# A change to a kernel

A Trainium2 kernel in Tile. Each change is traced through the code before it is run; then its result is given, and at the end why.

## The inputs

From the reference program:

~~~python
D_MODEL = 1024
BATCH = 1
SEQ = 512
DEPTH = 2
D_MIX = D_MODEL
GLA_HEADS = 4
GLA_DK = 64
GLA_DV = 128
GLA_WIDTH = GLA_HEADS * GLA_DV
GLA_KEY_WIDTH = GLA_HEADS * GLA_DK
GLA_GATE_RANK = 16
GLA_GATE_TEMP = 16.0
GLA_CHUNK = 64
MLA_HEADS = 4
MLA_NOPE = 128
MLA_ROPE = 64
MLA_QK = MLA_NOPE + MLA_ROPE
MLA_DV = 128
MLA_WIDTH = MLA_HEADS * MLA_DV
MLA_Q_RANK = 256
MLA_KV_RANK = 128
ROPE_THETA = 10000.0
Q_BLOCK = 128
EPS = 1e-6
IN_SPLITS = (GLA_KEY_WIDTH, GLA_KEY_WIDTH, GLA_WIDTH, GLA_GATE_RANK, GLA_WIDTH,
             MLA_Q_RANK, MLA_KV_RANK, MLA_ROPE, MLA_WIDTH)
D_IN = sum(IN_SPLITS)
DEPTH_2 = 1
HEAD_DIM = 64
DIL_GROUPS = ((128, 1), (512, 4), (2048, 16))
N_GROUPS = 3
HEADS_PER_GROUP = 4
N_ATTN_HEADS = N_GROUPS * HEADS_PER_GROUP
ATTN_W = N_ATTN_HEADS * HEAD_DIM
ATTN_OUT_W = HEADS_PER_GROUP * HEAD_DIM
BLK = 128
SGU_CHUNK = 128
SGU_GROUPS = 4
SGU_W = 512
SGU_GROUP_W = SGU_W // SGU_GROUPS
N_BRANCH = 2
MEM_LEN = 256
MEM_HEADS = 4
def setup_inputs(seed=0):
    out = dict(first_inputs(seed))
    for name, value in second_inputs(seed + 1).items():
        if name != "x":
            out[name + "_2"] = value
    return out
def setup_inputs(seed=0):
    import zlib
    import numpy as np
    out = dict(_drawn_inputs(seed))
    spreads = {}
    factors = {'b_gla_gate': 8.0,
     'gla_norm_g': 4.099,
     'mla_q_norm_g': 8.0,
     'mla_kv_norm_g': 8.0,
     'q_head_g': 8.0,
     'k_head_g': 8.0,
     'g_mix_2': 6.139,
     'b_gate_2': 3.853,
     'g_sgu_2': 8.0,
     'g_cross_2': 8.0,
     'g_mem_2': 8.0,
     'g_ffn_2': 11.857}
    for name, (base, spread) in spreads.items():
        noise = np.random.default_rng([zlib.crc32(name.encode()), seed]).standard_normal(out[name].shape)
        drawn = base * np.exp(spread * noise) if base else spread * noise
        out[name] = __import__('jax').numpy.asarray(drawn.astype(out[name].dtype))
    for name, factor in factors.items():
        out[name] = (out[name] * factor).astype(out[name].dtype)
    return out
~~~

## The kernel

This version passes the check below. Parts that the changes do not touch are left out, as marked.

~~~python
import math
from contextlib import ExitStack
import numpy as np
import concourse.bass as bass
import concourse.tile as tile
from concourse import mybir
from concourse._compat import with_exitstack
F32 = mybir.dt.float32
F32R = mybir.dt.float32r
I32 = mybir.dt.int32
AF = mybir.ActivationFunctionType
ALU = mybir.AluOpType
AX = mybir.AxisListType.X
PSUM = bass.MemoryType.PSUM
P = 128
T = 512
NT = T // P
D = 1024
KD = D // P
DEPTH = 2
EPS = 1e-6
NEG = -1.0e30
GLA_H, GLA_DK, GLA_DV, CH = 4, 64, 128, 64
MLA_H, NOPE, ROPE, MLA_DV = 4, 128, 64, 128
QK = NOPE + ROPE
Q_RANK, KV_RANK, LR = 256, 128, 16
A_W = Q_RANK + KV_RANK + ROPE + LR
GROUPS = ((128, 1), (512, 4), (2048, 16))
ATTN_W = 768
SGU_W = 512
MEM = 256
D_FF = 2816
FH = 11
UNIT = 2048
GC = {}
# ... lines 36 to 40 left out
N_GC = _c
ROW_W = Q_RANK + KV_RANK + 2 * QK
TWO_PI = 2.0 * math.pi
def _pi_parts():
    parts, rest = [], TWO_PI
    for bits in (5, 8, 8):
        e = math.floor(math.log2(rest))
        q = 2.0 ** (e - bits + 1)
        v = math.floor(rest / q) * q
        parts.append(v)
        rest -= v
    parts.append(float(np.float32(rest)))
    return parts
class Weights:
    def __init__(self, k, wts, sizes):
        self.k, self.wts, self.sizes = k, wts, sizes
        self.off = [0]
        for s in sizes:
            self.off.append(self.off[-1] + P * s)
        self.done = {}
        self.n = 0
        self.used = 0
    def ahead(self, upto):
        k, nc = self.k, self.k.nc
        while self.n <= min(upto, len(self.sizes) - 1):
            i, s = self.n, self.sizes[self.n]
            src = self.wts[self.off[i]:self.off[i + 1]].rearrange("(p c) -> p c", p=P)
            hi = k.whi.tile([P, UNIT], F32R, tag="whi", name=f"whi{i}")
            lo = k.wlo.tile([P, UNIT], F32R, tag="wlo", name=f"wlo{i}")
            h = (s // 2 + 7) // 8 * 8
            for a, b in ((0, h), (h, s)):
                raw = k.wraw.tile([P, UNIT // 2], F32, tag="wraw", name=f"wraw{i}_{a}")
# ... lines 73 to 80 left out
    def get(self, n, cols, ahead=1):
        self.ahead(self.used + n - 1 + ahead)
        out = []
        for i in range(self.used, self.used + n):
            hi, lo = self.done.pop(i)
            s = self.sizes[i]
            out.append(tuple(t[:, :s].rearrange("p (k c) -> p k c", c=cols) for t in (hi, lo)))
        self.used += n
        return out
class Fill:
    def __init__(self):
        self.g, self.due, self.n = [], [], 0
    def add(self, gen):
        self.g.append(gen)
    def later(self, d, fn):
        self.due.append((self.n + d, fn))
    def __call__(self, n=1):
# ... lines 98 to 109 left out
    def flush(self):
        while self.g or self.due:
            self()
class Layer:
    def __init__(self):
        self.fill = Fill()
        self.rqs, self.gexp, self.state = [], {}, None
        self.o, self.th, self.parts, self.ready, self.lat = {}, {}, {}, set(), {}
        self.scored = False
        self.oz = []
class K:
    def __init__(self, ctx, tc, I, out, sizes):
        self.ctx, self.tc, self.nc, self.I, self.out = ctx, tc, tc.nc, I, out
        pool = lambda n, b, **kw: ctx.enter_context(tc.tile_pool(name=n, bufs=b, **kw))
# ... lines 124 to 131 left out
        self.smp = pool("sm", 32)
        self.ps = {"z": pool("psz", 2, space=PSUM), "tr": pool("pst", 2, space=PSUM),
                   "s": pool("pss", 3, space=PSUM), "o": pool("pso", 1, space=PSUM)}
        self.W = Weights(self, I["wts"], sizes)
        self.uid = 0
    def name(self, p):
        self.uid += 1
        return f"{p}{self.uid}"
    def psum(self, kind, shape=(P, T)):
        return self.ps[kind].tile(list(shape), F32, tag=kind, name=self.name("ps" + kind))
    def ubig(self, shape=(P, 4, T), dt=F32):
        return self.up.tile(list(shape), dt, tag="u", name=self.name("u"))
    def big(self, shape=(P, 4, T), dt=F32):
        return self.bigp.tile(list(shape), dt, tag="big", name=self.name("big"))
    def t2(self, shape=(P, T), dt=F32):
        return self.t2p.tile(list(shape), dt, tag="t2", name=self.name("t2_"))
    def t1(self, shape=(P, 256), dt=F32):
        return self.t1p.tile(list(shape), dt, tag="t1", name=self.name("t1_"))
    def sm(self, n):
        return self.smp.tile([P, n], F32, tag="sm", name=self.name("sm"))
    def const(self, name, shape, src, dt=F32, eng=None):
        t = self.cst.tile(list(shape), dt, name=name)
        (eng or self.nc.gpsimd).dma_start(t[:], src)
        return t
    def mm3(self, out, lhsT, rhs, start, stop):
        mm = self.nc.tensor.matmul
        mm(out, lhsT[0], rhs[0], start=start, stop=False)
        mm(out, lhsT[0], rhs[1], start=False, stop=False)
        mm(out, lhsT[1], rhs[0], start=False, stop=stop)
    def split(self, hi, lo, src):
        self.nc.scalar.copy(hi, src)
        self.nc.vector.tensor_tensor(lo, src, hi.bitcast(F32), ALU.subtract)
    def transpose(self, out, in_, n=P):
        self.nc.tensor.transpose(out, in_, self.ident[0:n, 0:n])
    def rsqrt(self, out, a):
        n = a.shape[1]
        self.nc.gpsimd.tensor_tensor(out, a, self.mhalf[:, 0:n], ALU.pow)
    def rows(self, l):
        self.row = self.lay.tile([P, ROW_W], F32, name=f"rows{l}", tag="rows")
        self.nc.gpsimd.dma_start(self.row[:], self.I["rows"][l:l + 1, :].partition_broadcast(P))
        self.wgu = self.lay.tile([LR + 1, 256], F32, name=f"wgu{l}", tag="wgu")
        self.nc.gpsimd.dma_start(self.wgu[:], self.I["wgu"][l])
    def constants(self):
        nc, I, cst = self.nc, self.I, self.cst
        self.mhalf = cst.tile([P, 8], F32, name="mhalf")
        nc.vector.memset(self.mhalf[:], -0.5)
        nc.scalar.activation(self.sm(8)[:], self.mhalf[:], AF.Exp)
        x = [self.big(), self.big()]
        self.x = [x[k // 4][:, k % 4, :] for k in range(KD)]
        for k in range(KD):
            (nc.gpsimd if k else nc.sync).dma_start(self.x[k], self.xsrc[k * P:(k + 1) * P, :])
            if k == 5:
                self.rows(0)
            if k == 0:
                self.gcol = self.const("gcol", [P, N_GC], I["gcol"], eng=nc.sync)
        c = self.const("c128", [P, 5 * P + 2 + 32], I["c128"])
        self.ident = c[:, 0:P]
        self.u_cum = c[:, P:2 * P]
        self.u_suf = c[:, 2 * P:3 * P]
        self.cmask = c[:, 3 * P:4 * P]
        self.ones = c[:, 4 * P:5 * P]
        self.chi = c[:, 5 * P:5 * P + 2]
        self.ifr = c[:, 5 * P + 2:5 * P + 34]
        self.amask = self.const("amask", [P, P], I["amask"], I32)
        self.posi = self.const("posi", [P, NT], I["pos"], I32)
        self.bg05 = cst.tile([P, 16], F32, name="bg05")
        nc.vector.tensor_scalar(self.bg05[:], self.gcol[:, GC["bgate"]:GC["bgate"] + 16], 0.5,
                                None, ALU.mult)
    def rope_tables(self):
        nc, cst = self.nc, self.cst
        posf = self.sm(NT)
        nc.vector.tensor_copy(posf[:], self.posi[:])
        self.cos = self.lay.tile([P, NT, ROPE], F32, name="cos")
        self.sin = self.lay.tile([P, NT, ROPE], F32, name="sin")
        ang = self.t2([P, NT, 32])
        for t in range(NT):
            nc.vector.tensor_scalar(ang[:, t, :], self.ifr, posf[:, t:t + 1], None, ALU.mult)
        magic = 1.5 * 2.0 ** 23
        for dst, turn, shift in ((self.sin, 0.0, 0.0), (self.cos, 0.25, 0.5 * math.pi)):
            kk = self.t2([P, NT, 32])
            r = self.t2([P, NT, 32])
            nc.vector.tensor_scalar(kk[:], ang[:], 1.0 / TWO_PI, turn, ALU.mult, ALU.add)
            nc.vector.tensor_scalar(kk[:], kk[:], magic, None, ALU.add)
            nc.vector.tensor_scalar(kk[:], kk[:], -magic, None, ALU.add)
            src = ang
            for part in _pi_parts():
                nc.vector.scalar_tensor_tensor(r[:], kk[:], -part, src[:], ALU.mult, ALU.add)
                src = r
            lim = 3.1415925
            nc.vector.tensor_scalar(r[:], r[:], shift, lim, ALU.add, ALU.min)
            nc.vector.tensor_scalar(r[:], r[:], -lim, None, ALU.max)
            nc.scalar.activation(dst[:, :, 32:ROPE], r[:], AF.Sin)
            nc.vector.tensor_scalar(dst[:, :, 0:32], dst[:, :, 32:ROPE],
                                    1.0 if dst is self.cos else -1.0, None, ALU.mult)
    def load_x(self, src, tiles, eng):
        out = [tiles[k // 4][:, k % 4, :] for k in range(KD)]
        for k in range(KD):
            eng.dma_start(out[k], src[k * P:(k + 1) * P, :])
        return out
    def new_u(self):
        self.uh = [self.ubig(dt=F32R), self.ubig(dt=F32R)]
        self.ul = [self.ubig(dt=F32R), self.ubig(dt=F32R)]
        self.sq = self.t2()
    def u_chunk(self, k, x, gain):
        nc = self.nc
        if k == 0:
            self.new_u()
        g = self.gcol[:, GC[gain] + k:GC[gain] + k + 1]
        hi, lo = self.uh[k // 4][:, k % 4, :], self.ul[k // 4][:, k % 4, :]
        nc.scalar.activation(hi, x, AF.Identity, scale=g)
# ... lines 242 to 248 left out
    def u(self, k, cols):
        return (self.uh[k // 4][:, k % 4, cols], self.ul[k // 4][:, k % 4, cols])
    def r_cols(self, sq=None, nt=NT):
        nc = self.nc
        sq = self.sq if sq is None else sq
        ps = self.psum("tr")
        for t in range(nt):
            nc.tensor.matmul(ps[:, t:t + 1], sq[:, t * P:(t + 1) * P], self.ones[:, 0:1],
                             start=True, stop=True)
        a, r = self.sm(nt), self.sm(nt)
        nc.vector.tensor_scalar(a[:], ps[:, 0:nt], 1.0 / D, EPS, ALU.mult, ALU.add)
        self.rsqrt(r[:], a[:])
        return a, r
    def r_bcast(self, r, dst, nt=NT):
        nc = self.nc
        ps = self.psum("s")
        for t in range(nt):
            nc.tensor.matmul(ps[:, t * P:(t + 1) * P], r[:, t:t + 1].to_broadcast([P, P]),
                             self.ident, start=True, stop=True)
        nc.scalar.copy(dst, ps[:, 0:nt * P])
    def tok_proj(self, t_cols, units, n):
        z = self.psum("z")
        k = 0
        for hi, lo in units:
            for j in range(hi.shape[1]):
                self.mm3(z[:, 0:n], self.u(k, t_cols), (hi[:, j, :], lo[:, j, :]),
                         k == 0, k == KD - 1)
                k += 1
        return z
    def first_proj(self, n, gain):
        x = self.x
        zs = [self.psum(kind) for kind in "ssso"]
# ... lines 281 to 291 left out
        return zs
    def feat_proj(self, unit, cols, rhs, n=T, kind="z"):
        z = self.psum(kind)
        hi, lo = unit
        nk = len(rhs)
        for j in range(nk):
            self.mm3(z[:, 0:n], (hi[:, j, cols], lo[:, j, cols]), rhs[j], j == 0, j == nk - 1)
        return z
    def to_feat(self, src, dsth, dstl, t, gain=None):
        n = dsth.shape[1]
        ps = self.psum("tr", (P, 4, P))
        for c in range(n):
            self.transpose(ps[:, c, :], src[:, c * P:(c + 1) * P])
        ts = slice(t * P, (t + 1) * P)
        hi, lo = dsth[:, :, ts], dstl[:, :, ts]
        if gain is None:
            self.split(hi, lo, ps[:, 0:n, :])
        else:
            self.nc.scalar.activation(hi, ps[:, 0:n, :], AF.Identity, scale=gain)
            self.nc.vector.scalar_tensor_tensor(lo, ps[:, 0:n, :], gain, hi.bitcast(F32),
                                                ALU.mult, ALU.subtract)
    def post_a(self, L, t, z):
# ... lines 314 to 327 left out
        L.lat[t] = lr, z, rc
    def post_b(self, L, t):
        nc = self.nc
        lr, z, rc = L.lat[t]
        cn = self.t2()
        nc.vector.scalar_tensor_tensor(cn[:, 0:256], z[:, 0:256], rc[:, 0:1], L.g_q,
                                       ALU.mult, ALU.mult)
        nc.vector.scalar_tensor_tensor(cn[:, 256:384], z[:, 256:384], rc[:, 1:2], L.g_kv,
                                       ALU.mult, ALU.mult)
        L.lat[t] = lr, cn
    def post_c(self, L, t):
        nc = self.nc
        lr, cn = L.lat.pop(t)
        pst = self.psum("tr")
        self.transpose(pst[0:LR, 0:P], lr[:])
        nc.vector.tensor_copy(L.lrT[0:LR, t * P:(t + 1) * P], pst[0:LR, 0:P])
        self.to_feat(cn, L.ch, L.cl, t)
    def decays(self, L):
        nc = self.nc
        ex = self.big([P, NT, 256])
        for t in range(NT):
            ps = self.psum("s")
            nc.tensor.matmul(ps[:, 0:256], L.lrT[:, t * P:(t + 1) * P], L.wgu[:],
                             start=True, stop=True)
            nc.vector.tensor_scalar(L.la[:, t, :], ps[:, 0:256], 0.0, None, ALU.min)
            nc.vector.scalar_tensor_tensor(ex[:, t, :], L.la[:, t, :], 2.0, ps[:, 0:256],
                                           ALU.mult, ALU.subtract)
            nc.scalar.activation(ex[:, t, :], ex[:, t, :], AF.Exp)
        nc.scalar.activation(ex[:], ex[:], AF.Ln, bias=1.0)
        nc.vector.tensor_tensor(L.la[:], L.la[:], ex[:], ALU.subtract)
    def chunk_decays(self, L):
        nc = self.nc
        ps = self.psum("s", (P, 2, 2 * NT))
        for t in range(NT):
            for c in range(2):
                nc.tensor.matmul(ps[:, c, 2 * t:2 * t + 2], L.la[:, t, c * P:(c + 1) * P],
                                 self.chi, start=True, stop=True)
        L.dec = self.lay.tile([P, 2, 2 * NT], F32, tag="dec", name=self.name("dec"))
        nc.scalar.activation(L.dec[:], ps[:], AF.Exp)
    def queries(self, L, wq, t):
        nc = self.nc
        ts = slice(t * P, (t + 1) * P)
        qn, qp = self.t2((P, 4, P)), self.t1((P, 4, ROPE))
        sq_ = self.sm(4)
        junk = self.t1((P, QK))
        for b in range(2):
            z = self.psum("s")
            for k in range(2):
                bs = slice(b * 384, b * 384 + 384)
                self.mm3(z[:, 0:384], (L.ch[:, k, ts], L.cl[:, k, ts]),
                         (wq[0][:, k, bs], wq[1][:, k, bs]), k == 0, k == 1)
            zv = z[:, 0:384].rearrange("p (h d) -> p h d", h=2)
            hs = slice(2 * b, 2 * b + 2)
            nc.vector.tensor_tensor(qp[:, hs, :], zv[:, :, NOPE:QK],
                                    L.gqk[:, None, NOPE:QK].to_broadcast([P, 2, ROPE]), ALU.mult)
            nc.vector.tensor_tensor(qn[:, hs, :], zv[:, :, 0:NOPE],
                                    L.gqk[:, None, 0:NOPE].to_broadcast([P, 2, NOPE]), ALU.mult)
            for i in range(2):
                nc.scalar.activation(junk[:], zv[:, i, :], AF.Square,
                                     accum_out=sq_[:, 2 * b + i:2 * b + i + 1])
        nc.vector.tensor_scalar(sq_[:], sq_[:], QK * EPS, None, ALU.add)
        rs = self.lay.tile([P, 4], F32, tag="rqs", name=self.name("rqs"), bufs=4)
        self.rsqrt(rs[:], sq_[:])
        L.rqs.append(rs)
        qr = self.t1((P, 4, ROPE))
        self.rope(nc.gpsimd, qr, qp, slice(t, t + 1), 4)
        def nope():
            pq = self.psum("tr", (P, 4, P))
            for h in range(4):
                self.transpose(pq[:, h, :], qn[:, h, :])
            nc.scalar.copy(L.qT[:, :, ts], pq[:])
        def roped():
            pr = self.psum("tr", (P, 4, P))
            for b in range(2):
                self.transpose(pr[:, b, :], qr[:, 2 * b:2 * b + 2, :].rearrange("p h d -> p (h d)"))
            nc.scalar.copy(L.rT[:, 0:2, ts], pr[:, 0:2, :])
        L.fill.later(1, nope)
        L.fill.later(2, roped)
    def keys(self, L, wkv, t):
        nc = self.nc
# ... lines 408 to 411 left out
        for b in range(2):
            z = self.psum("s")
            self.mm3(z[:], (L.ch[:, 2, ts], L.cl[:, 2, ts]),
                     (wkv[0][:, b, :], wkv[1][:, b, :]), True, True)
            zv = z.rearrange("p (h d) -> p h d", h=2)
            sq = self.t1((P, 2, P))
# ... lines 418 to 427 left out
        def scaled():
            for b in range(2):
                nc.vector.tensor_tensor(kn[:, 2 * b:2 * b + 2, :], zk[b][:, :, 0:NOPE],
                                        rk[:, 2 * b:2 * b + 2, None].to_broadcast([P, 2, NOPE]),
                                        ALU.mult)
        def turn():
            pk = self.psum("tr", (P, 4, P))
            for h in range(4):
                self.transpose(pk[:, h, :], kn[:, h, :])
            nc.vector.tensor_copy(L.kT[:, :, ts], pk[:])
            pr = self.psum("tr", (P, 4, P))
            for b in range(2):
                self.transpose(pr[:, b, :], kr[:, 2 * b:2 * b + 2, :].rearrange("p h d -> p (h d)"))
            nc.scalar.copy(L.rT[:, 2:4, ts], pr[:, 0:2, :])
        L.fill.later(1, scaled)
        L.fill.later(2, turn)
    def gla_decay(self, L, t):
        nc = self.nc
        psb = self.psum("s")
        nc.tensor.matmul(psb[:, 0:256], self.u_cum, L.la[:, t, :], start=True, stop=True)
        nc.tensor.matmul(psb[:, 256:512], self.u_suf, L.la[:, t, :], start=True, stop=True)
        e = self.lay.tile([P, 3, 256], F32, tag="gexp", name=self.name("gexp"))
        nc.scalar.activation(e[:, 0, :], psb[:, 0:256], AF.Exp)
        nc.scalar.activation(e[:, 1, :], psb[:, 0:256], AF.Exp, scale=-1.0)
        nc.scalar.activation(e[:, 2, :], psb[:, 256:512], AF.Exp)
        L.gexp[t] = e
    def gla_qk(self, L, t, z):
        nc = self.nc
        e, r = L.gexp.pop(t), L.r
        q_ = self.t2()
        ke = self.lay.tile([P, 256], F32, tag="ke", name=self.name("ke"), bufs=2)
        nc.vector.scalar_tensor_tensor(q_[:, 0:256], z[:, 0:256], L.r8[:, t:t + 1], e[:, 0, :],
                                       ALU.mult, ALU.mult)
        nc.vector.scalar_tensor_tensor(q_[:, 256:512], z[:, 256:512], r[:, t:t + 1], e[:, 1, :],
                                       ALU.mult, ALU.mult)
        nc.vector.scalar_tensor_tensor(ke[:], z[:, 256:512], r[:, t:t + 1], e[:, 2, :],
                                       ALU.mult, ALU.mult)
        L.fill.later(1, lambda: self.gla_turn(L, t, q_, ke))
    def gla_turn(self, L, t, q_, ke):
        nc = self.nc
        pst = self.psum("tr", (P, 4, P))
        for c in range(4):
            self.transpose(pst[:, c, :], q_[:, c * P:(c + 1) * P])
        qkT = self.lay.tile([P, 4, P], F32, tag="qkT", name=self.name("qkT"), bufs=2)
        nc.scalar.copy(qkT[:], pst[:])
        st = [L.state, None]
        last = t == NT - 1
        pus = [self.psum("tr", (P, 2, P)) for _ in range(1 if last else 2)]
        for i in range(2):
            for c, pu in enumerate(pus):
                cs = slice(CH * c, CH * c + CH)
                for par in range(2):
                    h = 2 * i + par
                    nc.tensor.matmul(pu[64 * par:64 * par + 64, i, :],
                                     ke[cs, h * 64:(h + 1) * 64], L.v[cs, t, h * P:(h + 1) * P],
                                     start=True, stop=True)
        for c, pu in enumerate(pus):
            n = 2 * t + c
            new = self.lay.tile([P, 2, P], F32, tag="state", name=self.name("st"), bufs=3)
            if L.state is None:
                nc.vector.tensor_copy(new[:], pu[:])
            else:
                for pr in range(2):
                    nc.vector.scalar_tensor_tensor(new[:, pr, :], L.state[:, pr, :],
                                                   L.dec[:, pr, n:n + 1], pu[:, pr, :],
                                                   ALU.mult, ALU.add)
            L.state = new
            if c == 0:
                st[1] = new
        L.fill.later(1, lambda: self.gla_scores(L, t, qkT, st))
    def gla_scores(self, L, t, qkT, st):
        nc = self.nc
        pas = [self.psum("s", (P, 4, P)) for _ in range(2)]
        for i in range(2):
            for par in range(2):
                b = slice(64 * par, 64 * par + 64)
                nc.tensor.matmul(pas[par][:, i, :], qkT[b, 2 + i, :], qkT[b, i, :],
                                 start=True, stop=True)
        for par in range(2):
            nc.vector.copy_predicated(self.AT[:, par::2, :],
                                      self.amask[:, None, :].to_broadcast([P, 2, P]),
                                      pas[par][:, 0:2, :])
        L.fill.later(1, lambda: self.gla_out(L, t, qkT, st))
    def gla_out(self, L, t, qkT, st):
        nc = self.nc
        po = [self.psum("s", (P, 4, P)), self.psum("s", (P, 4, P))]
        css = [slice(CH * c, CH * c + CH) for c in range(2)]
        for i in range(2):
            for par in range(2):
# ... lines 517 to 526 left out
        og = self.lay.tile([P, 4, P], F32, tag="o", name=self.name("og"), bufs=4)
# ... lines 528 to 533 left out
        def normed():
            for par in range(2):
                nc.vector.tensor_tensor(og[:, par::2, :], po[par][:, 0:2, :],
                                        r4[:, 2 * par:2 * par + 2, None].to_broadcast([P, 2, P]),
                                        ALU.mult)
            L.o["g", t] = og
            self.gated(L, "g", t)
# ... lines 541 to 566 left out
    def mla_turn(self, L, t, h, p):
        nc = self.nc
        pt = self.psum("tr", (P, 4, P))
        for j in range(t + 1):
            self.transpose(pt[:, j, :], p[:, j * P:(j + 1) * P])
        pT = self.t2((P, 4, P))
        if h % 2:
            nc.vector.tensor_copy(pT[:, 0:t + 1, :], pt[:, 0:t + 1, :])
        else:
            nc.scalar.copy(pT[:, 0:t + 1, :], pt[:, 0:t + 1, :])
        return pT
    def mla_values(self, L, t, h, pT, den):
# ... lines 579 to 581 left out
        for j in range(t + 1):
            nc.tensor.matmul(L.po[:, h, :], pT[:, j, :], L.vm[:, j, h * P:(h + 1) * P],
                             start=j == 0, stop=j == t)
        if h == MLA_H - 1:
            rd = self.sm(4)
            nc.vector.reciprocal(rd[:], den[:])
            om = self.lay.tile([P, 4, P], F32, tag="o", name=self.name("om"), bufs=4)
# ... lines 589 to 592 left out
    def attention(self, L):
        its = [(t, hp) for t in range(NT) for hp in range(2)]
        p, pT = {}, {}
        for i in range(len(its) + 2):
# ... lines 597 to 607 left out
            if i == len(its) - 1:
                L.scored = True
                L.parts["m"] = self.big(dt=F32R), self.big(dt=F32R)
                for t in range(NT):
                    self.to_out(L, "m", t)
            L.fill()
    def gate(self, L, kind, t, z):
        nc = self.nc
        th = self.t2()
        nc.scalar.activation(th[:], z[:], AF.Tanh, scale=L.rh[:, t:t + 1])
        nc.vector.scalar_tensor_tensor(th[:], th[:], 1.0, z[:], ALU.add, ALU.mult)
        L.th[kind, t] = th
        self.gated(L, kind, t)
    def gated(self, L, kind, t):
        if (kind, t) not in L.th or (kind, t) not in L.o:
            return
        o = L.o[kind, t].rearrange("p h v -> p (h v)")
        self.nc.vector.scalar_tensor_tensor(o, o, L.rh[:, t:t + 1], L.th.pop((kind, t))[:],
                                            ALU.mult, ALU.mult)
        L.ready.add((kind, t))
        self.to_out(L, kind, t)
    def to_out(self, L, kind, t):
        if (kind, t) not in L.ready or (kind == "m" and not L.scored):
            return
        if kind not in L.parts:
            L.parts[kind] = self.big(dt=F32R), self.big(dt=F32R)
        oh, ol = L.parts[kind]
        L.ready.discard((kind, t))
        o = L.o.pop((kind, t)).rearrange("p h v -> p (h v)")
        L.fill.later(1, lambda: self.to_feat(o, oh, ol, t, L.gain[kind]))
    def tok_fill(self, n, evac, before=None):
        units = self.W.get(2, n)
        for t in range(NT):
            if before is not None:
                before(t)
            z = self.psum("z")
            for half, (hi, lo) in enumerate(units):
                for j in range(4):
                    k = 4 * half + j
                    self.mm3(z[:, 0:n], self.u(k, slice(t * P, (t + 1) * P)),
                             (hi[:, j, :], lo[:, j, :]), k == 0, k == KD - 1)
                if half:
                    evac(t, z)
                yield
    def out_fill(self, L):
        (unit,) = self.W.get(1, T)
        oh, ol = L.parts["g"]
        for m in range(4):
            z = self.psum("zzss"[m])
            cols = slice(m * P, (m + 1) * P)
            for j in range(4):
                self.mm3(z[:], (unit[0][:, j, cols], unit[1][:, j, cols]),
                         (oh[:, j, :], ol[:, j, :]), j == 0, False)
            L.oz.append(z)
            yield
    def layer(self, l):
        nc, W = self.nc, self.W
        L = Layer()
# ... lines 666 to 668 left out
        row, L.wgu = self.row, self.wgu
        L.g_q, L.g_kv = row[:, 0:256], row[:, 256:384]
        gq, gk = row[:, 384:576], row[:, 576:768]
        L.gain = {"g": self.gcol[:, GC["gla"] + l:GC["gla"] + l + 1], "m": None}
        L.ch, L.cl = self.big([P, 3, T], F32R), self.big([P, 3, T], F32R)
        L.kpe = self.lay.tile([P, NT, ROPE], F32, tag="kpe", name=self.name("kpe"))
        L.kpr = self.lay.tile([P, NT, ROPE], F32, tag="kpr", name=self.name("kpr"))
        L.la = self.lay.tile([P, NT, 256], F32, tag="la", name=self.name("la"))
        L.lrT = self.t2([LR + 1, T])
        nc.vector.memset(L.lrT[:], 1.0)
        L.skp = self.sm(NT)
        fill = L.fill
        def roots():
            a, L.r = self.r_cols()
            L.ea = self.sm(NT)
            nc.vector.tensor_scalar(L.ea[:], a[:], EPS, None, ALU.mult)
        vfill = self.tok_fill(T, lambda t, z: nc.scalar.mul(L.v[:, t, :], z[:], L.r[:, t:t + 1]))
        if l == 0:
            zs = self.first_proj(A_W, "n0")
            roots()
            for t in range(NT):
                self.post_a(L, t, zs[t])
            self.rope_tables()
            L.v = self.big()
            fill.add(vfill)
            fill(2)
            for t in range(NT):
                self.post_b(L, t)
                if t:
                    fill()
                    self.post_c(L, t - 1)
            fill()
            self.post_c(L, NT - 1)
        else:
            units = W.get(2, A_W)
            chunks = [(hi[:, j, :], lo[:, j, :]) for hi, lo in units for j in range(4)]
            zs = [self.psum(kind) for kind in "ssso"]
            def latent(t, ks):
                for k in ks:
                    self.mm3(zs[t][:, 0:A_W], self.u(k, tsl[t]), chunks[k], k == 0, k == KD - 1)
# ... lines 709 to 730 left out
        L.r8, L.rh = self.sm(NT), self.sm(NT)
        nc.vector.tensor_scalar(L.r8[:], L.r[:], GLA_DK ** -0.5, None, ALU.mult)
        nc.vector.tensor_scalar(L.rh[:], L.r[:], 0.5, None, ALU.mult)
        L.gqk = self.lay.tile([P, QK], F32, name=f"gqk{l}", tag="gqk")
        nc.vector.tensor_tensor(L.gqk[:, 0:NOPE], gq[:, 0:NOPE], gk[:, 0:NOPE], ALU.mult)
        nc.vector.tensor_copy(L.gqk[:, NOPE:QK], gq[:, NOPE:QK])
        L.qT, L.rT = self.big(), self.big()
# ... lines 738 to 741 left out
        nc.gpsimd.tensor_tensor(kg[:], L.kpe[:], gk[:, None, NOPE:QK].to_broadcast([P, NT, ROPE]),
                                ALU.mult)
        self.rope(nc.gpsimd, L.kpr, kg, slice(0, NT), NT)
        fill()
        for t in range(1, NT):
            self.queries(L, wq, t)
            fill()
        L.kT, L.vm = self.big(), self.big()
        (wkv,) = W.get(1, T, ahead=0)
        self.chunk_decays(L)
        fill.add(self.tok_fill(T, lambda t, z: self.gla_qk(L, t, z),
                               lambda t: self.gla_decay(L, t)))
        fill.add(self.tok_fill(T, lambda t, z: self.gate(L, "g", t, z)))
        fill.add(self.tok_fill(T, lambda t, z: self.gate(L, "m", t, z)))
        for t in range(NT):
            self.keys(L, wkv, t)
            fill(4 if t == NT - 1 else 1)
        self.attention(L)
        self.output(L, ("n1", "mix")[l], l)
    def output(self, L, gain, l):
        nc, W, fill = self.nc, self.W, L.fill
        xn = self.dram.tile([D, T], F32, name=f"x{l}")
        xs = {}
        def load(k):
            if k < KD:
                xs[k] = self.t2()
                nc.sync.dma_start(xs[k][:], self.xsrc[k * P:(k + 1) * P, :])
        def done(k, z):
            self.add_x(xs[k][:], z)
            self.u_chunk(k, xs[k][:], gain)
            nc.sync.dma_start(xn[k * P:(k + 1) * P, :], xs[k][:])
            load(k + 2)
# ... lines 774 to 776 left out
        load(1)
        (oh, ol), (ph, pl) = L.parts["g"], L.parts["m"]
        (unit,) = W.get(1, T)
        for m in range(4):
# ... lines 781 to 786 left out
        units = W.get(2, T)
        rhs = [(x[:, j, :], y[:, j, :]) for x, y in ((oh, ol), (ph, pl)) for j in range(4)]
        for m in range(4):
            cols = slice(m * P, (m + 1) * P)
# ... lines 791 to 797 left out
    def add_x(self, x, z):
        self.nc.vector.tensor_tensor(x, z[:], x, ALU.add)
    def rope(self, eng, dst, src, ts, n):
        a = self.t1((P, n, ROPE))
        h = ROPE // 2
        cc, sn = (x[:, ts, :].to_broadcast([P, n, ROPE]) for x in (self.cos, self.sin))
        eng.tensor_tensor(a[:], src[:], cc, ALU.mult)
        eng.tensor_tensor(dst[:, :, 0:h], src[:, :, h:ROPE], sn[:, :, 0:h], ALU.mult)
        eng.tensor_tensor(dst[:, :, h:ROPE], src[:, :, 0:h], sn[:, :, h:ROPE], ALU.mult)
        eng.tensor_tensor(dst[:], dst[:], a[:], ALU.add)
    def memory(self):
        nc = self.nc
        mh, ml = self.big([P, KD, MEM], F32R), self.big([P, KD, MEM], F32R)
        sq = self.mxp.tile([P, MEM], F32, name="sqmem")
# ... lines 812 to 824 left out
    def feat_fill(self, cols, rhs, evac):
        (unit,) = self.W.get(1, cols)
        for c in range(cols // P):
            z = self.psum("z")
            cs = slice(c * P, (c + 1) * P)
            for k in range(KD):
                self.mm3(z[:], (unit[0][:, k, cs], unit[1][:, k, cs]), rhs[k],
                         k == 0, k == KD - 1)
                if k == KD // 2 - 1:
                    yield
            evac(c, z)
            yield
# ... lines 837 to 850 left out
    def mixer(self, scope):
        nc, W, tc = self.nc, self.W, self.tc
        self.mxp = scope.enter_context(tc.tile_pool(name="mxp", bufs=1))
        self.bigp = scope.enter_context(tc.tile_pool(name="bigm", bufs=6))
        att_scope = ExitStack()
        self.att = att_scope.enter_context(tc.tile_pool(name="att", bufs=1))
# ... lines 857 to 862 left out
        gsg = self.mxp.tile([P, T], F32, name="gsg")
        nc.gpsimd.dma_start(gsg[:], self.I["gsgu"].partition_broadcast(P))
        wsT = self.mxp.tile([P, 4, P], F32, name="wsT")
# ... lines 866 to 872 left out
        mx = self.att.tile([P, 12, 4], F32, tag="mx", name="mx", bufs=1)
        va = []
        for g in range(3):
# ... lines 876 to 878 left out
            for j in range(4):
# ... lines 880 to 884 left out
                elif R is None:
                    R = self.mxp.tile([P, T], F32, name="Rmix")
# ... lines 887 to 899 left out
            vt = self.att.tile([P, NT, 4, 64], F32, tag=f"va{g}", name=f"va{g}", bufs=1)
# ... lines 901 to 907 left out
            for t in range(NT):
# ... lines 909 to 918 left out
                for par in range(2):
                    if g == 0:
                        S = S1[t // 2][:, t % 2, par::2, 256 - n:256]
                        bias = tb1[:, par::2, 256 - n:256]
                    else:
                        S = S23[g - 1][:, t, par::2, :]
# ... lines 925 to 928 left out
        fill = Fill()
# ... lines 930 to 935 left out
        den = self.att.tile([P, 12, 4], F32, tag="den", name="den", bufs=1)
        sel = self.att.tile([4, 4, 64], F32, tag="sel", name="sel", bufs=1)
# ... lines 938 to 949 left out
        def probs(g, t, h):
            return S1[t // 2][:, t % 2, h, :] if g == 0 else S23[g - 1][:, t, h, :]
        def exps(i):
            if i < len(parts):
                hp, g, bl = parts[i]
                for t, off, _, _ in bl:
                    if off == (0 if g or t else P):
                        for h in (2 * hp, 2 * hp + 1):
                            S = probs(g, t, h)[:, off:]
                            nc.scalar.activation(S, S, AF.Exp, bias=nM[:, 4 * min(g, 1) + t, h:h + 1],
                                                 accum_out=den[:, 4 * g + t, h:h + 1])
        def turn(i):
            hp, g, bl = parts[i]
            out = []
            for h in (2 * hp, 2 * hp + 1):
                pt = self.psum("tr", (P, 4, P))
                for j, (t, off, _, _) in enumerate(bl):
                    self.transpose(pt[:, j, :], probs(g, t, h)[:, off:off + P])
                pT = self.t2((P, 4, P))
                nc.vector.tensor_copy(pT[:, 0:len(bl), :], pt[:, 0:len(bl), :])
                out.append(pT)
            return out
# ... lines 972 to 999 left out
        br = br_scope.enter_context(tc.tile_pool(name="br", bufs=1))
        ysh = br.tile([P, 4, T], F32R, name="ysh")
        ysl = br.tile([P, 4, T], F32R, name="ysl")
        th = {}
        def gates(m):
            def evac(i, z):
                th[m, i] = self.t2()
                nc.vector.tensor_tensor(th[m, i][:], z[:], R[:], ALU.mult)
            return evac
# ... lines 1009 to 1015 left out
        def normed(t):
            junk, ss, rv = self.t2(), self.sm(1), self.sm(1)
            v = ysb[:, t, :]
            nc.scalar.activation(junk[:], v, AF.Square, accum_out=ss[:])
            nc.vector.tensor_scalar(ss[:], ss[:], 1.0 / SGU_W, EPS, ALU.mult, ALU.add)
            self.rsqrt(rv[:], ss[:])
            fill.later(1, lambda: nc.vector.scalar_tensor_tensor(v, v, rv[:], gsg[:],
                                                                 ALU.mult, ALU.mult))
            fill.later(2, lambda: mixed(t))
        def mixed(t):
            pm = self.psum("s", (P, 4, P))
            for g in range(4):
                nc.tensor.matmul(pm[:, g, :], wsT[:, g, :], ysb[:, t, g * P:(g + 1) * P],
                                 start=True, stop=True)
            for g in range(4):
                gs = slice(g * P, (g + 1) * P)
                nc.vector.scalar_tensor_tensor(ysb[:, t, gs], pm[:, g, :],
                                               self.gcol[:, bs + g:bs + g + 1],
                                               zu[:, t, gs], ALU.add, ALU.mult)
            fill.later(1, lambda: self.to_feat(ysb[:, t, :], ysh, ysl, t))
# ... lines 1036 to 1076 left out
    def maxima(self, mx, fill):
        nc = self.nc
        tsl = [slice(t * P, (t + 1) * P) for t in range(NT)]
        M = self.t2()
# ... lines 1081 to 1091 left out
        ps = self.psum("s")
# ... lines 1093 to 1097 left out
        self.nM = self.att.tile([P, 8, 4], F32, tag="nM", name="nM", bufs=1)
        nc.vector.tensor_scalar(self.nM[:], psv[:, 0:8, :], -1.0, None, ALU.mult)
    def spread(self, den, sel, oT, yh, yl, fill):
        nc = self.nc
        nc.vector.tensor_tensor(den[:, 4:8, :], den[:, 4:8, :], den[:, 8:12, :], ALU.add)
        M = self.t2()
# ... lines 1104 to 1120 left out
    def cross(self):
# ... lines 1122 to 1126 left out
        R = self.t1()
# ... lines 1128 to 1132 left out
        fill = Fill()
        def mem_k(hp):
            (unit,) = W.get(1, 256)
            for b in range(2):
                z = self.feat_proj(unit, slice(b * P, (b + 1) * P), rhs, MEM)
                nc.vector.tensor_tensor(mkT[:, 2 * hp + b, :], z[:, 0:MEM], R[:], ALU.mult)
                yield
# ... lines 1140 to 1152 left out
        PT = [self.big([P, 2, 2, T]), self.big([P, 2, 2, T])]
# ... lines 1154 to 1169 left out
        def turn(hp, t, p):
            pt = self.psum("tr", (P, 2, 2, P))
            for b in range(2):
                for m in range(2):
                    self.transpose(pt[:, b, m, :], p[:, b, m * P:(m + 1) * P])
            if t % 2:
                nc.vector.tensor_copy(PT[hp][:, :, :, tsl[t]], pt[:])
            else:
                nc.scalar.copy(PT[hp][:, :, :, tsl[t]], pt[:])
# ... lines 1179 to 1205 left out
    def ffn(self, scope):
        nc, W = self.nc, self.W
        self.bigp = scope.enter_context(self.tc.tile_pool(name="bigf", bufs=6))
        fp = scope.enter_context(self.tc.tile_pool(name="ffn", bufs=1))
        tsl = [slice(t * P, (t + 1) * P) for t in range(NT)]
        rhs = [self.u(k, slice(0, T)) for k in range(KD)]
        R = None
        for half in range(2):
            ah = [self.big(dt=F32R) for _ in range(3)]
            al = [self.big(dt=F32R) for _ in range(3)]
            for f in range(FH):
# ... lines 1217 to 1221 left out
                if first:
                    _, r = self.r_cols()
                    zu = self.feat_proj(unit, slice(P, 2 * P), rhs)
                    R, Rh = fp.tile([P, T], F32, name="Rf"), fp.tile([P, T], F32, name="Rh")
# ... lines 1226 to 1245 left out
        ss = fp.tile([P, 2, NT], F32, name="ssf")
        def finish(n, t, z):
            nc.vector.tensor_tensor(y[n][:, t, :], z[:], y[n][:, t, :], ALU.add)
            junk = self.t2()
            nc.scalar.activation(junk[:], y[n][:, t, :], AF.Square, accum_out=ss[:, n, t:t + 1])
# ... lines 1251 to 1284 left out
    def run(self):
        tc, nc = self.tc, self.nc
        self.xsrc = self.I["xT"]
        with ExitStack() as scope:
            self.lay = scope.enter_context(tc.tile_pool(name="lay", bufs=1))
            self.bigp = scope.enter_context(tc.tile_pool(name="bigl", bufs=7))
            self.constants()
            self.AT = self.lay.tile([P, 4, P], F32, name="AT")
# ... lines 1293 to 1295 left out
        res = self.ctx.enter_context(tc.tile_pool(name="res", bufs=1))
        x = [res.tile([P, 4, T], F32, name=f"x{i}") for i in range(2)]
# ... lines 1298 to 1302 left out
def tile_body(ctx: ExitStack, tc: tile.TileContext, I, out, sizes):
    K(ctx, tc, I, out, sizes).run()
def _kpack(w, rows, cols):
    w = w[rows][:, cols]
    k = w.shape[0] // P
    return w.reshape(k, P, -1).transpose(1, 0, 2).reshape(P, -1)
def _units(I):
    U = []
    r_ = lambda a, b: slice(a * P, b * P)
    for l in range(DEPTH):
        w = I["w_in"][l]
        a_cols = np.r_[1552:2000, 1024:1040]
        two = lambda c: [_kpack(w, r_(0, 4), c), _kpack(w, r_(4, 8), c)]
        U += two(a_cols)
        U += two(slice(512, 1024))
# ... lines 1318 to 1335 left out
    for mp in range(KD // 2):
        for m in (2 * mp, 2 * mp + 1):
            cols = np.r_[gl + m * P:gl + m * P + P, gl + D + m * P:gl + D + m * P + P]
            U.append(_kpack(w, slice(None), cols))
        c = slice(mp * 256, mp * 256 + 256)
        U.append(np.concatenate([_kpack(wa, slice(None), c), _kpack(ws, slice(None), c)], 1))
    for mp in range(4):
        U.append(_kpack(I["w_out_2"][0], slice(None), slice(mp * 256, mp * 256 + 256)))
# ... lines 1344 to 1351 left out
    for half in range(2):
        for f in range(half * FH, half * FH + FH):
            cols = np.r_[f * P:f * P + P, D_FF + f * P:D_FF + f * P + P]
            U.append(_kpack(gu, slice(None), cols))
        if half == 0:
# ... lines 1357 to 1362 left out
def _slopes():
    n = 12
    pow2 = lambda m: [(2.0 ** (-8.0 / m)) ** (i + 1) for i in range(m)]
    c = 2 ** int(math.floor(math.log2(n)))
    s = pow2(c) + pow2(2 * c)[0::2][:n - c]
    return np.array(sorted(s, reverse=True), dtype=np.float32).reshape(3, 4)
def _shape_constants():
    i = np.arange(P)
    same = (i[:, None] // CH) == (i[None, :] // CH)
    cum = np.where(same & (i[:, None] <= i[None, :]), 1.0 / 16.0, 0.0)
    suf = np.where(same & (i[:, None] > i[None, :]), 1.0 / 16.0, 0.0)
    cmask = np.where(i[None, :] <= i[:, None], 0.0, NEG)
    chi = np.where((i[:, None] // CH) == np.arange(2)[None, :], 1.0 / 16.0, 0.0)
    ifr = np.float32(10000.0) ** (-np.arange(0, ROPE, 2, dtype=np.float32) / np.float32(ROPE))
    c128 = np.concatenate([np.eye(P), cum, suf, cmask, np.ones((P, P)), chi,
                           np.broadcast_to(ifr, (P, 32))], 1).astype(np.float32)
    amask = (same & (i[:, None] <= i[None, :])).astype(np.int32)
    sl = _slopes()
    steps = (i[:, None] + P) - np.arange(2 * P)[None, :]
    ok = (steps >= 0) & (steps <= P)
    b1 = np.stack([np.where(ok, -sl[0, h] * (steps * 1).astype(np.float32), NEG) for h in range(4)], 1)
    d = i[:, None] - i[None, :]
    b2 = np.stack([np.where(d >= 0, -sl[1, h] * (d * 4).astype(np.float32), NEG) for h in range(4)], 1)
    ok3 = (d >= 0) & (d % 4 == 0)
    b3 = np.stack([np.where(ok3, -sl[2, h] * (d * 4).astype(np.float32), NEG) for h in range(4)], 1)
    tb = np.concatenate([b.reshape(P, -1) for b in (b1, b2, b3)], 1).astype(np.float32)
    return c128, amask, tb
def _layout(I):
    col = lambda v: np.asarray(v).reshape(-1, P).T
    c128, amask, tb = _shape_constants()
    units = _units(I)
    A = {
        "wts": np.concatenate([np.ascontiguousarray(u).reshape(-1) for u in units]),
        "xT": I["x"][0].T,
        "memT": I["mem_2"][0].T,
        "pos": I["positions"].reshape(NT, P).T,
        "gcol": np.concatenate([col(I["norm_g"][0]), col(I["norm_g"][1]), col(I["g_mix_2"]),
                                col(I["g_cross_2"]), col(I["g_mem_2"]), col(I["g_ffn_2"]),
                                col(I["b_gate_2"]), I["b_sgu_spatial_2"][0].T, I["gla_norm_g"].T], 1),
        "rows": np.concatenate([I["mla_q_norm_g"], I["mla_kv_norm_g"], I["q_head_g"],
                                I["k_head_g"]], 1),
        "wgu": np.concatenate([I["w_gla_gate_up"], I["b_gla_gate"][:, None, :]], 1),
        "gsgu": I["g_sgu_2"],
        "gfin": I["g_final_2"][None],
        "wsT": I["w_sgu_spatial_2"][0].transpose(2, 0, 1),
        "c128": c128, "amask": amask, "tb": tb,
    }
    return {k: np.ascontiguousarray(v) for k, v in A.items()}, [u.shape[1] for u in units]
def build(A, sizes):
    import concourse.bacc as bacc
    nc = bacc.Bacc("TRN2", target_bir_lowering=False, num_devices=1)
    I = {k: nc.dram_tensor(k, v.shape, mybir.dt.from_np(v.dtype), kind="ExternalInput").ap()
         for k, v in A.items()}
    out = nc.dram_tensor("out_0_dram", (T, D), F32, kind="ExternalOutput").ap()
    with tile.TileContext(nc) as tc:
        tile_body(tc, I, out, sizes)
    return nc
def kernel(**inputs):
    from concourse.bass_utils import run_bass_kernel_spmd
    A, sizes = _layout({k: np.asarray(v) for k, v in inputs.items()})
    nc = build(A, sizes)
    r = run_bass_kernel_spmd(nc, [A], core_ids=[0])
    return np.asarray(r.results[0]["out_0_dram"])[None]
~~~

## The check

Each version is built for the chip and then run in the instruction-level simulator with its race detector on. The run must end, and the outputs must be finite and agree with the reference within bounds. A version can fail by a data race, a semaphore race, a deadlock, NaN or inf, wrong values, a read of memory that it has not written, or a refusal by the build. The simulator fills memory that was never written with NaN and refuses most reads of bytes that still belong to an earlier tile. Tile gives a tile its slot at its first write; tiles of one tag take their slots in the order in which the code first writes them, while other ready work may be reordered; a deadlock over slots is found when the kernel is built.

## Change 1, to the kernel above

~~~diff
--- before.py
+++ after.py
@@ -355,15 +355,6 @@
             nc.scalar.activation(ex[:, t, :], ex[:, t, :], AF.Exp)
         nc.scalar.activation(ex[:], ex[:], AF.Ln, bias=1.0)
         nc.vector.tensor_tensor(L.la[:], L.la[:], ex[:], ALU.subtract)
-    def chunk_decays(self, L):
-        nc = self.nc
-        ps = self.psum("s", (P, 2, 2 * NT))
-        for t in range(NT):
-            for c in range(2):
-                nc.tensor.matmul(ps[:, c, 2 * t:2 * t + 2], L.la[:, t, c * P:(c + 1) * P],
-                                 self.chi, start=True, stop=True)
-        L.dec = self.lay.tile([P, 2, 2 * NT], F32, tag="dec", name=self.name("dec"))
-        nc.scalar.activation(L.dec[:], ps[:], AF.Exp)
     def queries(self, L, wq, t):
         nc = self.nc
         ts = slice(t * P, (t + 1) * P)
@@ -454,6 +445,11 @@
     def gla_qk(self, L, t, z):
         nc = self.nc
         e, r = L.gexp.pop(t), L.r
+        if t < NT - 1:
+            pd = self.psum("tr", (P, 2, P))
+            for pr in range(2):
+                self.transpose(pd[:, pr, :], e[:, 0, pr * P:(pr + 1) * P])
+            nc.vector.tensor_copy(L.dec[:, :, 2 * t:2 * t + 2], pd[:, :, CH - 1::CH])
         q_ = self.t2()
         ke = self.lay.tile([P, 256], F32, tag="ke", name=self.name("ke"), bufs=2)
         nc.vector.scalar_tensor_tensor(q_[:, 0:256], z[:, 0:256], L.r8[:, t:t + 1], e[:, 0, :],
@@ -634,7 +630,7 @@
         oh, ol = L.parts[kind]
         L.ready.discard((kind, t))
         o = L.o.pop((kind, t)).rearrange("p h v -> p (h v)")
-        L.fill.later(1, lambda: self.to_feat(o, oh, ol, t, L.gain[kind]))
+        L.fill.later(2, lambda: self.to_feat(o, oh, ol, t, L.gain[kind]))
     def tok_fill(self, n, evac, before=None):
         units = self.W.get(2, n)
         for t in range(NT):
@@ -691,7 +687,7 @@
             self.rope_tables()
             L.v = self.big()
             fill.add(vfill)
-            fill(2)
+            fill()
             for t in range(NT):
                 self.post_b(L, t)
                 if t:
@@ -748,7 +744,7 @@
             fill()
         L.kT, L.vm = self.big(), self.big()
         (wkv,) = W.get(1, T, ahead=0)
-        self.chunk_decays(L)
+        L.dec = self.lay.tile([P, 2, 2 * NT], F32, tag="dec", name=self.name("dec"))
         fill.add(self.tok_fill(T, lambda t, z: self.gla_qk(L, t, z),
                                lambda t: self.gla_decay(L, t)))
         fill.add(self.tok_fill(T, lambda t, z: self.gate(L, "g", t, z)))
~~~

### Trace

1. The hunks in order.
 (a) `chunk_decays` is removed: one `s` PSUM tile, eight matmuls against `self.chi`, the allocation of `L.dec` [128, 2, 8], and one Exp that wrote all eight columns.
 (b) `gla_qk` gains, under `if t < NT - 1`, one `tr` PSUM tile `pd` [128, 2, 128], two transposes of `e[:, 0, ...]`, and a VectorE copy into `L.dec[:, :, 2 * t:2 * t + 2]`.
 (c) `to_out` moves `to_feat` from `later(1, ...)` to `later(2, ...)`, which touches the `o` tiles (4 slots) and `L.parts`.
 (d) For layer 0, `fill(2)` becomes `fill()`, which moves the steps of `vfill`.
 (e) `self.chunk_decays(L)` becomes the bare allocation of `L.dec`, tag `dec`, in pool `lay` with bufs=1.

2. Does the new value equal the old one? The old column 2t+c held exp of sum(la)/16 over the 64 tokens of chunk c, through `chi`, whose entries are 1/16. The tile `e[:, 0, :]` is `Exp` of `u_cum` applied to `la`. In `cum`, entry (k, m) is 1/16 when k and m share a chunk and k <= m, so row 63 of the product is the full sum of chunk 0 and row 127 that of chunk 1. After the transpose these rows are columns 63 and 127 of `pd`. The slice `pd[:, :, CH - 1::CH]` starts at 63 with step 64 over 128 columns, which gives two elements. The copied shape is [128, 2, 2] on both sides. The partition is the feature within block `pr`, as in the old layout. The mathematics is right for every column that is copied.

3. Are the operands of the new block legal? The transposes read SBUF F32 [128, 128] with `self.ident` and write 512-byte pieces of one PSUM bank, 1 KiB in all. The copy reads PSUM and writes SBUF fp32 on VectorE. The Trainium skill's PSUM page says VectorE may read PSUM at a multiple of the element size, and these offsets are multiples of 4 bytes. The operands are legal.

4. Is `e` still alive? `gla_decay(t)` writes `e` and puts it in `L.gexp[t]`. `gla_qk(t)` pops it before the transposes, and the next `gexp` tile comes with `before(t + 1)`, later in program order. The single slot is released only after the two new PE reads, which Tile tracks as accesses. `pd` takes a `tr` slot and is released by one copy that waits on nothing but the two transposes. No hazard appears here.

5. Which columns of `L.dec` are written? Column by column:
 - t=0: `2 * t:2 * t + 2` is 0:2.
 - t=1: 2:4.
 - t=2: 4:6.
 - t=3: `if t < NT - 1` is 3 < 3, which is false, so nothing is written.
 So columns 6 and 7 get no writer. Hunk (e) only allocates, and the printed code has no memset of `L.dec`.

6. Are columns 6 or 7 read? The reader is in `gla_turn`: `last = t == NT - 1` and `pus = [... for _ in range(1 if last else 2)]`, then `for c, pu in enumerate(pus): n = 2 * t + c`.
 - t=0: c=0 has `L.state is None`, so it copies and skips `dec`. c=1 reads n=1, written at t=0.
 - t=1: n=2 and 3, written at t=1.
 - t=2: n=4 and 5, written at t=2.
 - t=3: `last` is true and `pus` has one member, so c=0 and n=6.
 At t=3 `L.state` is the tile from t=2, so the `else` branch runs: `nc.vector.scalar_tensor_tensor(new[:, pr, :], L.state[:, pr, :], L.dec[:, pr, n:n + 1], pu[:, pr, :], ...)` with n=6, for pr=0 and pr=1. The guard in `gla_qk` treats the whole last tile as unneeded, but only the second chunk of the last tile is. Column 6 is the decay from chunk 6 to chunk 7. The old Exp over `ps[:]` wrote it.

7. Could column 6 hold good bytes by chance? In layer 0 the tag `dec` gets its only slot in `lay`, the pool opened at the start of `run`. The tile's writes cover columns 0 to 5 only, so column 6 is a read of memory that this version has not written. In layer 1 the slot is the same one, and column 6 would be unwritten again. The read is certain on every schedule, since no instruction writes those bytes.

8. Where does the value go? `new` becomes `st[1]`, handed to `gla_scores` and `gla_out`. Part of `gla_turn`'s lines and the state read in `gla_out` are left out, but the call passes `st` on to `gla_out`, so the second chunk of t=3 would carry the unfilled value into `og`, the residual and the output. If the read were let through, with the simulator's NaN fill it would appear as NaN there. The unwritten read is the earlier event and the cause.

9. Hunk (c): does the extra step lose a transposition? For kind `m`, `to_out` runs in `attention` at `i == len(its) - 1`, which is i=7, and the loop goes on to i=9. `L.fill()` runs at i=7, 8 and 9, so the printed loop leaves three calls after the due entry is made. For kind `g` the reader is `out_fill`, and the place where it is added is in the left-out part of `output`. The `og` and `om` tiles share four `o` slots, and `to_feat` releases an `og` slot one step later. Whether that order of first writes still works cannot be formed from the printed lines, since `__call__` and `attention` are partly left out. It stays open as a possible fault, not a shown one.

10. Hunk (d): does `vfill` still finish in time? It yields 8 times. The layer 0 path now gives 1 call, then 3 in the loop over t, then 1, so 5. After the shared part come one `fill()` and three more in the `queries` loop, so 9 at least, with any calls in the left-out lines on top. Nine covers the eighth step, where `evac(3, z)` writes `L.v[:, 3, :]`. `L.v` is first read in `gla_turn`, whose own `tok_fill` is added later. The weight order also holds: `W.get(2, n)` of `vfill` runs at the first `fill()`, before any later `W.get`. This closes.

11. Weighing. The certain fault is the read of `L.dec[:, pr, 6:7]` at t=3 in layer 0, with only columns 0:6 written. Above it in order there is only the unproved slot question of step 9, which would show at build time; no printed line shows a cycle there. NaN in the output would be a consequence of the same read if that were let through, not an earlier event. The forecast is a read of memory that was never written.

Verdict before the run: it reads memory that it has not written, or goes out of bounds (chance of passing: 2 in 100).

### Result

The version read memory that it had not written, or went out of bounds.

~~~text
RuntimeError: Attempt to read data for sbuf tensor dec126_824 (id: 131) accessed memory that's uninitialized
~~~

## Trying a fix

Steps 5 to 7 found it. The `dec` in `dec126_824` is the name given in `self.name("dec")`, and 126 is the count from that call; 824 and id 131 are the tool's. Column 6, read at t=3, lacks a writer because of `if t < NT - 1`, so the guard goes.

~~~diff
--- before.py
+++ after.py
@@ -446,9 +446,8 @@
         nc = self.nc
         e, r = L.gexp.pop(t), L.r
-        if t < NT - 1:
-            pd = self.psum("tr", (P, 2, P))
-            for pr in range(2):
-                self.transpose(pd[:, pr, :], e[:, 0, pr * P:(pr + 1) * P])
-            nc.vector.tensor_copy(L.dec[:, :, 2 * t:2 * t + 2], pd[:, :, CH - 1::CH])
+        pd = self.psum("tr", (P, 2, P))
+        for pr in range(2):
+            self.transpose(pd[:, pr, :], e[:, 0, pr * P:(pr + 1) * P])
+        nc.vector.tensor_copy(L.dec[:, :, 2 * t:2 * t + 2], pd[:, :, CH - 1::CH])
         q_ = self.t2()
         ke = self.lay.tile([P, 256], F32, tag="ke", name=self.name("ke"), bufs=2)
~~~

The four calls now write columns 0:2, 2:4, 4:6 and 6:8, each before its `gla_turn`, in both layers. One more `tr` tile per layer has a single copy as its reader, as at t=0 to 2, so no new cycle over the two slots is expected. The build already got past the slot order of `later(2, ...)`. A late `to_feat` against `out_fill` could still have been hidden, but the eight steps of the `m` gate likely separate them. Chance of passing: 88 in 100.

The patched version passed the check.

The pass confirms that the missing writer of column 6 was the fault, and the patch cures it; the patched version was not run on a chip. It gives up skipping the last tile: column 7 is now written and has no reader. Keeping a branch that copies column 6 alone at t = 3 would also do. That eight `m` gate steps come before `out_fill` was a guess at left-out lines. No run tested `later(2, ...)` or `fill()` alone.

## Why change 1 failed

The rule that decides the case comes from the check's statement: every byte that a VectorE instruction reads as an input needs an earlier write, and allocating a tile writes none. Before the change one Exp in `chunk_decays` wrote all eight columns, so no index that `gla_turn` forms could miss. A chip would be harmed too (not run): the code supplies no decay for chunk 6, so leftover SBUF bytes would scale the state.

The trace in hindsight. Step 6 decided it, on step 5's column count; both hold. At least two statements are false, and neither of these bears on the forecast. Step 8 says that part of `gla_turn`'s lines is left out, but `gla_turn` is printed whole. Step 4 says that the copy "waits on nothing but the two transposes", but in layer 1 at t = 0 it is the first write of the new `dec` tile, so it also waits for the single slot that layer 0's tile held.

Step 9 left open whether `later(2, ...)` upsets the order over the four `o` slots, since `__call__` and `attention` are partly left out. The patched version keeps that line and passed, which settles it for the build and simulator. Step 9's three calls hold only for `m` tiles that are ready at i = 7; the loop's two extra iterations suggest that the tile of t = 3 is ready later, though the deciding lines are left out. The same pass shows that `vfill` still fills `L.v` in time, but it does not test step 10's count of calls, since how `__call__` steps the generators is left out. Step 8's path to the output rested partly on left-out lines of `gla_out`; the read itself did not.

To carry over. When one write of a whole tile is replaced by writes per iteration under a guard, list the columns each iteration writes and match them against every index the reader forms, the last iteration first. A last tile that skips one of its two chunks still needs the other chunk's column.
